# A change to a kernel

A Trainium2 kernel in raw Bass. Each change is traced through the code before it is run; then its result is given, and at the end why.

## The inputs

From the reference program:

~~~python
D_MODEL = 1024
BATCH = 1
SEQ = 512
DEPTH = 1
D_MIX = D_MODEL
D_CONF = D_MIX // 4
D_ATT = D_MIX // 4
D_SC = D_MIX // 4
D_POOL = D_MIX - D_CONF - D_ATT - D_SC
HEAD_DIM = 64
N_ATT_HEADS = D_ATT // HEAD_DIM
CONF_KERNEL = 31
SC_KERNEL = 3
POOL_WINDOWS = (2, 4, 8, 16)
N_POOL_GROUPS = len(POOL_WINDOWS)
POOL_GROUP_DIM = D_POOL // N_POOL_GROUPS
D_FF = 4 * D_MODEL
D_PLE = 256
Q_BLOCK = 128
EPS = 1e-6
SPLITS = (2 * D_CONF, D_ATT, D_ATT, D_ATT, N_ATT_HEADS, D_SC, D_SC, D_SC, D_POOL)
D_IN = sum(SPLITS)
SPLIT_IDX = tuple(int(s) for s in np.cumsum(SPLITS)[:-1])
HQ_A = 8
HKV_A = 2
DH_A = 64
WINDOW = 128
BLOCK_A = 128
H_B = 4
DK_B = 128
DV_B = 256
GK_RANK = 16
GATE_NORMALIZER = 16.0
CHUNK_B = 64
SUB_B = 16
D_FF_2 = 2816
CONV_W = 3
QA_W = HQ_A * DH_A
KVA_W = HKV_A * DH_A
QKB_W = H_B * DK_B
VB_W = H_B * DV_B
SPLITS_2 = (QA_W, KVA_W, KVA_W, QKB_W, QKB_W, VB_W, VB_W, GK_RANK, D_MODEL, D_MODEL)
_drawn_inputs = setup_inputs
def setup_inputs(seed=0):
    out = dict(first_inputs(seed))
    for name, value in second_inputs(seed + 1).items():
        if name != "x":
            out[name + "_2"] = value
    return out
def setup_inputs(seed=0):
    import zlib
    import numpy as np
    out = dict(_drawn_inputs(seed))
    spreads = {}
    factors = {'b_forget': 8.0,
     'conf_ln_g': 3.285,
     'conf_ln_b': 8.0,
     'pool_scale': 2.877,
     'g_ple_pre': 5.432,
     'ln_mix_g_2': 3.074,
     'q_norm_g_2': 8.0,
     'k_norm_g_2': 8.0,
     'sinks_2': 200.0,
     'b_gk_2': 7.726,
     'gla_norm_g_2': 7.176,
     'ln_ffn_g_2': 2.71,
     'conv_b_2': 8.0}
    for name, (base, spread) in spreads.items():
        noise = np.random.default_rng([zlib.crc32(name.encode()), seed]).standard_normal(out[name].shape)
        drawn = base * np.exp(spread * noise) if base else spread * noise
        out[name] = jnp.asarray(drawn.astype(out[name].dtype))
    for name, factor in factors.items():
        out[name] = (out[name] * factor).astype(out[name].dtype)
    return out
~~~

## The kernel

This version passes the check below. Parts that the changes do not touch are left out, as marked.

~~~python
import concourse.bass as bass
from concourse import mybir
from contextlib import ExitStack
import numpy as np
F32 = mybir.dt.float32
F32R = mybir.dt.float32r
I32 = mybir.dt.int32
U32 = mybir.dt.uint32
ACT = mybir.ActivationFunctionType
ALU = mybir.AluOpType
AX = mybir.AxisListType
T = 512
EPS = 1e-6
NEG = -1e30
BIG = 3e38
CH = 8
# ... lines 17 to 24 stand in the diff
WINDOW = 3
def cols(a):
    return slice(0, T) if a is None else slice(T // 2 * a, T // 2 * a + T // 2)
def parts(a):
    return (0, 1) if a is None else (a,)
# ... lines 30 to 32 left out
    at = 0
# ... lines 34 to 81 left out
    def up(self, sem, *event, by=1):
        self.count[sem] = self.count.get(sem, 0) + by
        self.value[event] = (sem, self.count[sem])
        return (self.sems[sem] if self.sems else None), by
    def also(self, event, *other):
        self.value[other] = self.value[event]
# ... lines 88 to 104 left out
    def wait_ge(self, sem, value):
        if sem is not None and self.seen.get(sem.name, 0) < value:
            self.e.wait_ge(sem, value)
            self.seen[sem.name] = value
def unit1(u):
    return 2 * (u // 8) + u % 2, u % 8 // 2
def block(name, r0, c0, nr=128, nc=128):
    return ((0, 0, name, r0, nr, c0, nc),)
# ... lines 113 to 116 left out
        self.id = i
        self.bank = bank
        self.before = before
class Pair:
    def __init__(self, i, s, c, units, f):
        self.id = i
# ... lines 123 to 127 left out
PRODUCT_UNIT = {1: (0, 0), 2: (0, 1), 3: (3, 0), 4: (1, 1), 5: (2, 0), 6: (2, 1), 7: (1, 0)}
UNIT_ENDS = {6: 2, 2: 0, 3: 3, 4: 1}
class Order:
    def __init__(self, sections=()):
        self.found = []
        self.cut = set()
        self.npairs = 0
        self.pair_at = {}
        self.last_plain = {}
# ... lines 137 to 139 left out
        self.pair_units = {}
        starts = {c for c, s in sections}
        c = 0
        while c < NCHUNK:
            if c in starts:
                self.pair_units[c] = {}
                for kind in (2, 0, 3, 1):
                    self.pair_units[c][kind] = len(self.units)
                    self.units.append((kind, c))
                c += 2
            else:
                self.unit_of[c] = len(self.units)
# ... lines 152 to 161 stand in the diff
        for c in range(NCHUNK):
            may = list(range(NRAW)) + ([extra[c]] if c in extra else [])
            b = min(may, key=lambda q: held.get(q, -NRAW + q if q < NRAW else -NRAW - 1))
            self.raw.append(b)
            self.raw_before.append(held.get(b))
            held[b] = c
        self.raw_next = {b: c for c, b in enumerate(self.raw_before) if b is not None}
# ... lines 169 to 172 left out
        self.turn = 0
        self.banks = (0, 1, 2, 3)
# ... lines 175 to 182 left out
    def say(self, *step):
        self.steps.append(step)
# ... lines 185 to 189 left out
    def ring(self):
        i = min((j for j in self.banks if not self.open[j]), key=lambda j: self.closed[j])
        self.open[i] = True
        return self.bank(i)
    def close(self, tile):
        self.open[tile.bank] = False
        self.turn += 1
        self.closed[tile.bank] = self.turn
# ... lines 198 to 205 left out
    def rest(self):
        for k in self.upper:
            kind, c = self.units[k]
# ... lines 209 to 223 left out
        return self.pair_units[c][3] if c in self.pair_units else self.pair_units[c - 1][1]
    def units_before(self, c):
        before = max((q for q in self.pair_units if q < c), default=None)
        return None if before is None else self.pair_units[before][2]
    def align(self):
        if len(self.plan) % CH:
            self.rest()
            self.cut.add(len(self.plan))
            while len(self.plan) % CH:
                self.plan.append(())
# ... lines 234 to 246 left out
    def block(self, tile, spec, x, first, last, rows=128):
        self.say("mm", tile, self.weight(spec), x, first, last, rows)
        self.tick()
    def tile(self, specs, xs):
        t = self.ring()
        for j, (spec, x) in enumerate(zip(specs, xs)):
            self.block(t, spec, x, j == 0, j == len(specs) - 1)
        return t
    def pair(self, s, first, second, f, post):
        c = len(self.plan) // CH
        assert len(self.plan) % CH == 0
        self.found.append((c, s))
        for spec in (first, second):
            for half in (0, 1):
                self.plan.extend(spec[j] for j in range(half, 8, 2))
        p = Pair(self.npairs, s, c, self.pair_units.get(c), f)
        self.npairs += 1
        p.before = self.in_stage.get(s, [None, None])[-2]
        self.in_stage.setdefault(s, [None, None]).append(p)
        for slot, k in enumerate(SLOTS):
            self.tick()
            if slot == 0:
                p.x = self.ring()
            if slot == 1:
                p.z = self.ring()
            if slot == 3:
                p.y = self.ring()
            for at, what, arg in ((1, "s_snap", 1), (2, "s_snap", 5), (3, "s_snap", 6), (4, "s_c11", None),
                                  (5, "s_snap", 7), (6, "s_c12", None)):
                if slot == at:
                    self.say(what, p, arg)
            if slot == 4:
                self.close(p.y)
            if slot == 6:
                self.say("s_c22", p)
                self.close(p.z)
            if slot in (0, 3, 4, 6):
                self.convert(self.converted + 1)
                self.rest()
            self.say("mm_s", p, k)
            self.tick()
        self.beside(post(p))
    def forms(self, s):
        self.say("t_diff", s)
        yield 4
        self.say("t_u", s)
        yield 3
        self.say("t_2", s)
        yield 3
        self.say("t_3", s)
# ... lines 297 to 303 stand in the diff
        ids = []
        def step(t, j):
            if j == 0:
                ids.append(self.weight(tuple((0, n * q, name, 128 * q, 128, c0, n) for q in range(8))))
            self.say("mm_narrow", t, ids[0], kind, n, j)
# ... lines 309 to 365 left out
    def beside(self, g):
        self.sides.append([g, 1])
# ... lines 368 to 380 left out
    def paced(self, *steps):
        def take():
            for step in steps:
                step()
                yield 1
        g = take()
        next(g)
        self.beside(g)
    def finish(self, until=None):
        while self.sides and not (until and until()):
            inside, self.inside = self.inside, False
            self.tick()
            self.inside = inside
# ... lines 394 to 467 left out
    def post(self, n, direct, fill):
        self.sums(n, direct)
        fill[0]()
        b = self.bank(5)
        self.say("spread", n, b)
        fill[1]()
        return lambda m: self.say("residual", n, m, b)
# ... lines 475 to 484 left out
    def head_halves(self, s, post, specs, mid):
# ... lines 486 to 488 left out
        turn = [(got[q], specs[q]) for q in (4, 5, 0, 1, 2, 3)]
        ids = {}
        order = [(j, a) for a in range(2) for j in range(WINDOW)] + [(j, None) for j in range(WINDOW, 8)]
# ... lines 492 to 567 left out
    def mixer1(self, ready):
        fm = lambda c0: column("w_in", c0)
        A = [("A1", j) for j in range(8)]
# ... lines 571 to 640 left out
        def taken(*ms):
# ... lines 642 to 708 left out
    def pooling(self, j):
# ... lines 710 to 714 left out
        yield 2
# ... lines 716 to 735 stand in the diff
            self.say("up_second", p)
            self.close(p.x)
            yield 2
# ... lines 739 to 767 stand in the diff
                self.say("ple_proj", m, t)
                self.close(t)
        proj(range(4))
        add = self.post("p2", 1, [lambda: proj(range(4, 6)), lambda: proj([6])])
        def ready(m):
            add(m)
# ... lines 774 to 785 left out
        def square(m, a=None):
            self.say("square", "p3", m, 8, a)
        def parts_of(a, *ms):
            first = a not in sums_in
# ... lines 790 to 820 left out
    def mixer2(self, post):
        name = "w_in_2"
        A = [("A4", j) for j in range(8)]
        at = lambda n, o=0: COLS2[n][0] + o
# ... lines 825 to 887 left out
            t = self.tile(specs, [("Y2", j) for j in range(4)])
# ... lines 889 to 1059 left out
    def mlp2(self, ready):
        A = [("A5", j) for j in range(8)]
        fa = lambda f: column("w_ffn_in_2", 128 * f)
        fu = lambda f: column("w_ffn_in_2", 2816 + 128 * f)
        self.say("clear4")
        out = self.head("5", ready, [fa(0), fa(1), fu(0), fu(1), fa(2), fu(2)], self.wide(fa(3), "A5"))
        def first(f, t):
            self.say("ffn_a", f, t)
            self.close(t)
        def second(f, t):
            self.say("ffn_u", f, t)
            self.close(t)
        self.paced(lambda: first(0, out[0]), lambda: first(1, out[1]), lambda: second(0, out[2]),
# ... lines 1073 to 1112 stand in the diff
        self.nc = nc
        self.dram = dram
        self.bank = psum
# ... lines 1116 to 1120 left out
        self.WR = f("WR", [128, NRAW, CH * 128])
# ... lines 1122 to 1128 left out
        at = self.at
# ... lines 1130 to 1155 left out
        self.Y1 = at("Y1", 78.5, [128, 8, T])
        self.TR1 = at("TR1", 66.5, [128, 2, T])
# ... lines 1158 to 1176 stand in the diff
        self.TG = at("TG", 4, [128, 8, T])
        self.QS = at("QS", 20, [128, 8, T])
# ... lines 1179 to 1204 left out
        self.MGH = at("MGH", 50, [128, 8, T], F32R)
        self.MGL = at("MGL", 90, [128, 8, T], F32R)
# ... lines 1207 to 1220 stand in the diff
        self.GG4 = at("GG4", 98.25, [128, 2, T])
# ... lines 1222 to 1231 left out
    def at(self, name, kb, shape, dt=F32):
        return self.nc.alloc_sbuf_tensor_at(name, shape, dt, offset=self.base + int(kb * 1024))
# ... lines 1234 to 1246 left out
    def x(self, kind, j):
        h, l = {"A": (self.AH, self.AL), "B1": (self.BH, self.BL), "D1": (self.DH, self.DL), "C1": (self.CHh, self.CLl),
                "F1": (self.FH1, self.FL1), "P1": (self.PH, self.PL), "Y2": (self.YAH, self.YAL),
# ... lines 1250 to 1266 stand in the diff
        j = {5: 1, 6: 2, 7: 3, 4: 4}.get(k)
        if j:
            return tuple(a[:, i, :] for a in self.t_form(s, j))
# ... lines 1270 to 1281 stand in the diff
                "p3": (self.SQ2, self.AC2[:]), "4": (self.SQ3, self.QA2[:, 0, :]), "5": (self.SQ4, self.AC4[:])}[n]
# ... lines 1283 to 1304 left out
    def rbc(self, s):
        return {"1": self.RBC1, "2": self.RBC2, "3": self.RBC2, "4": self.RBC3, "5": self.RBC4}[s]
    def post(self, n):
        return {"p1": (self.Y1, self.TR1), "p2": (self.Y2, self.TR2), "p3": (self.Y2, self.TR2)}[n]
# ... lines 1309 to 1321 left out
def w_source(m, order, k):
    kind, c = order.units[k]
# ... lines 1324 to 1326 left out
def sync_program(e, w, order, at, m):
    d = m.dram
    def load_first():
        e.dma_start(m.H[:, 0:1, :], d["xT"][:, 0:1, :]).then_inc(*at.up("x0", "x", 0, by=16))
        e.dma_start(m.WR[:, 0, FIRST:], d["ws"][0, :, FIRST:]).then_inc(*at.up("w_first1", "w_raw0", 1, by=16))
# ... lines 1332 to 1342 left out
    def w_load(c):
        b, before = order.raw[c], order.raw_before[c]
        if before == 0:
            w.wait_ge(*at("w_hi0", 1))
            w.wait_ge(*at("w_lo0", 1))
        elif before is not None:
# ... lines 1349 to 1355 stand in the diff
        w.wait_ge(*at("forget_c"))
        w.wait_ge(*at("clear1", 4))
        e.dma_start(m.QA1[64:65, :, :], cc).then_inc(*at.up("c_rows", "c_rows", 0, by=16))
        w.wait_ge(*at("forget_n"))
# ... lines 1360 to 1367 stand in the diff
            w.wait_ge(*at("y4", 2, i))
            e.dma_start(d["out"][:, i, :], m.Y4[:, i, :]).then_inc(*at.up(f"out{i % 4}", "out", i, by=16))
    run = {"load_first": load_first, "w_load": w_load, "forget2": forget2, "ple_load": ple_load, "down2": down2}
    for name, *a in order.steps:
        if name in run:
            run[name](*a)
    for i in range(4, 8):
        w.wait_ge(*at("out", i))
def tensor_program(e, w, order, at, m):
    ident, one = m.c("ident"), m.c("one")
    first = [True]
    def weights(i, n=1):
        k, o = order.unit_of[i // CH], (i % CH) * 128
        if k == 0:
            w.wait_ge(*at("w_hi0", int(o >= FIRST)))
            w.wait_ge(*at("w_lo0", int(o >= FIRST)))
        else:
            w.wait_ge(*at("w_hi", k))
            w.wait_ge(*at("w_lo", k))
        return (k, m.WH[:, k % NW, o:o + 128 * n], m.WL[:, k % NW, o:o + 128 * n],
                (i + n) % CH == 0 or i + n in order.cut)
    def mm_s(p, k):
        kind, half = PRODUCT_UNIT[k]
        u = p.units[kind]
        w.wait_ge(*at("w_hi", u))
        w.wait_ge(*at("w_lo", u))
# ... lines 1394 to 1397 left out
        if k in (6, 7, 4, 3):
            w.wait_ge(*at("snap", p.id, {6: 1, 7: 6, 4: 7, 3: 5}[k]))
# ... lines 1400 to 1780 left out
    run = {"mm": mm, "mm_s": mm_s, "mm_half": mm_half, "mm_hi": mm_hi, "mm_lo": mm_lo, "mm_tokens": mm_tokens, "mm_values": mm_values, "mm_narrow": mm_narrow, "warm_first": warm_first, "warm": warm, "sum_parts": sum_parts, "sums": sums, "spread": spread,
# ... lines 1782 to 1789 left out
def scalar_program(e, w, order, at, m):
    def w_hi(k):
        kind, c = order.units[k]
        H = m.WH[:, k % NW, :]
        if kind in (None, 0):
# ... lines 1795 to 1803 left out
    def s_snap(p, k):
# ... lines 1805 to 1812 left out
    def t_u(s):
# ... lines 1814 to 1819 left out
    def t_split(s, j):
# ... lines 1821 to 1837 left out
    def x_hi(s, i, a=None):
# ... lines 1839 to 1844 left out
    def square(n, i, direct, a=None):
# ... lines 1846 to 1880 left out
        e.activation(p, p, ACT.Copy, scale=m.ST1[:, 6 + 3 * u:7 + 3 * u]).then_inc(*at.up("probs1", "probs1", u))
# ... lines 1882 to 1893 left out
    def glu_gate(j, t):
# ... lines 1895 to 1902 left out
    def ln_out(t):
        for j in range(2):
# ... lines 1905 to 1909 left out
            e.activation(m.CHh[:, j, :], m.SG[:, j, :], ACT.Copy).then_inc(*at.up("x_hi", "x_hi", "C1", j))
    def pool_hi(j):
        w.wait_ge(*at("pool_means", j))
        e.activation(m.DH[:, j, :], m.DD[:, j, :], ACT.Copy).then_inc(*at.up("x_hi", "x_hi", "D1", j))
    def sc_h(j, t):
        w.wait_ge(*at("sc_u", j))
        e.activation(m.SC[:, 1, :], m.SU[:, 0:T], ACT.Copy, scale=m.p("w_sc", 3 * j)).then_inc(
            *at.up("sc_first", "sc_tap", j, 0))
    def sc_b(j, t):
        w.wait_ge(*at("sc_y", j))
        e.activation(m.BH[:, 4 + j, :], m.SC[:, 2, :], ACT.Copy).then_inc(*at.up("x_hi", "x_hi", "B1", 4 + j))
    def mix1(i, t, n, a=None):
        if n == 0:
            w.wait_ge(*at("full", t.id))
            e.activation(m.Y1[:, i, :], m.bank[t.bank][:], ACT.Copy).then_inc(*at.up("y1", "y1", 0, i))
            at.also(("y1", 0, i), "read", t.id)
    def ple_in():
        w.wait_ge(*at("ple"))
        e.activation(m.PH[:], m.PR[:], ACT.Copy).then_inc(*at.up("x_hi", "x_hi", "P1", 0))
        at.also(("x_hi", "P1", 0), "x_hi", "P1", 1)
# ... lines 1930 to 1936 stand in the diff
        if f >= 2:
            w.wait_ge(*at("x_lo", "F1", f - 2))
        e.activation(m.UB[:, f % 2, :], m.bank[t.bank][:], ACT.Relu).then_inc(*at.up("relu1", "relu1", f))
# ... lines 1940 to 1946 stand in the diff
        w.wait_ge(*at("s_c22", p.id))
        e.activation(m.snap(p, 2), m.bank[p.x.bank][:, cols(0)], ACT.Copy).then_inc(*at.up("snap", "snap", p.id, 4))
        at.also(("snap", p.id, 4), "read", p.x.id)
    def ple_proj(i, t):
        w.wait_ge(*at("full", t.id))
        e.activation(m.PJ[:, i, :], m.bank[t.bank][:], ACT.Copy).then_inc(*at.up("ple_proj", "ple_proj", i))
# ... lines 1953 to 1957 left out
    def gk_weights():
        w.wait_ge(*at("gku"))
        w.wait_ge(*at("rbc", "4"))
        e.activation(m.GKR[:], m.GKU[:], ACT.Copy).then_inc(*at.up("gk_round", "gk_round"))
    def gk_low(t):
        w.wait_ge(*at("gk_zero"))
        w.wait_ge(*at("gk_low"))
        for r in (64, 0):
            e.activation(m.GX[r:r + 16, :], m.PT2[0:16, 0, :], ACT.Copy).then_inc(*at.up("gk_high", "gk_high"))
    def va_turn(t):
        w.wait_ge(*at("full", t.id))
        e.activation(flat(m.VA2), m.bank[t.bank][:], ACT.Copy).then_inc(*at.up("va", "va"))
# ... lines 1970 to 2051 left out
    def gn_out(hh, eh, t):
        i = 2 * hh + eh
        w.wait_ge(*at("gn_gated", i))
        e.activation(m.YBH[:, i, :], m.G1[:, i, :], ACT.Copy).then_inc(*at.up("x_hi", "x_hi", "Z2", i))
# ... lines 2056 to 2067 left out
    def ya_split(j):
        w.wait_ge(*at("ya", 3))
        e.activation(m.YAH[:, j, :], m.YA[:, j, :], ACT.Copy).then_inc(*at.up("x_hi", "x_hi", "Y2", j))
# ... lines 2071 to 2076 left out
        w.wait_ge(*at("gate_b", i))
        e.activation(g, g, ACT.Sigmoid).then_inc(*at.up("gate_sig", "gb_sig", i))
# ... lines 2079 to 2086 stand in the diff
        w.wait_ge(*at("ffn_a", f))
        if f >= 4:
            w.wait_ge(*at("ffn_u", f - 4))
        e.activation(c, m.AP4[:, s, 2:2 + T], ACT.Identity, scale=m.p("conv_w", 3 * f + 2),
                     bias=m.p("conv_b", f)).then_inc(*at.up("ffn_tap", "ffn_tap", f))
        w.wait_ge(*at("ffn_conv", f))
# ... lines 2093 to 2106 stand in the diff
           "ple_gate": ple_gate, "gk_weights": gk_weights, "gk_low": gk_low, "va_turn": va_turn, "decay1": decay1, "qk_square": qk_square, "qk_rows": qk_rows,
# ... lines 2108 to 2110 left out
           "branch_b": branch_b, "ffn_a": ffn_a, "ffn_u": ffn_u}
# ... lines 2112 to 2114 left out
def vector_program(e, w, order, at, m):
    def w_lo0(p):
        s = (slice(0, FIRST), slice(FIRST, CH * 128))[p]
        w.wait_ge(*at("w_hi0", p))
        e.tensor_tensor(m.WL[:, 0, s], m.WR[:, 0, s], m.WH[:, 0, s].bitcast(F32), ALU.subtract).then_inc(
            *at.up("w_lo", "w_lo0", p))
    def w_lo(k):
        kind, c = order.units[k]
# ... lines 2123 to 2126 left out
        if kind == 3:
            e.tensor_tensor(L[:, 0:512], m.raw(order.raw[c])[:, 512:1024], H[:, 0:512], ALU.subtract).then_inc(
# ... lines 2129 to 2134 stand in the diff
        w.wait_ge(*at("snap", p.id, 1))
        e.tensor_tensor(x, x, m.bank[p.y.bank][:, cols(0)], ALU.add).then_inc(*at.up("s_c", "s_c11", p.id))
        at.also(("s_c11", p.id), "read", p.y.id)
    def s_c12(p, _):
        x = m.snap(p, 1)
        w.wait_ge(*at("s_full", p.id, 3))
        w.wait_ge(*at("snap", p.id, 6))
        e.tensor_tensor(x, x, m.bank[p.z.bank][:, cols(0)], ALU.add).then_inc(*at.up("s_c", "s_c12", p.id))
        at.also(("s_c12", p.id), "read", p.z.id)
    def t_2(s):
        w.wait_ge(*at("t_diff", s))
        w.wait_ge(*at("t_u", s))
# ... lines 2147 to 2149 left out
        ins.then_inc(*at.up("t_raw", "t_2", s))
    def t_3(s):
        w.wait_ge(*at("t_u", s))
# ... lines 2153 to 2155 left out
        ins.then_inc(*at.up("t_raw", "t_3", s))
    def t_4(s):
        w.wait_ge(*at("t_2", s))
# ... lines 2159 to 2161 left out
        ins.then_inc(*at.up("t_raw", "t_4", s))
    def t_split(s, j):
# ... lines 2164 to 2176 left out
    def x_lo(s, i, a=None):
# ... lines 2178 to 2186 left out
        e.tensor_tensor(l, source, h.bitcast(F32), ALU.subtract).then_inc(*at.up("x_lo", "x_lo", kind, j))
# ... lines 2188 to 2206 left out
    def rsqrt_norm(n, t, a):
# ... lines 2208 to 2214 left out
    def rbc(s, t):
        w.wait_ge(*at("full", t.id))
        e.tensor_copy(m.rbc(s)[:], m.bank[t.bank][:]).then_inc(*at.up("rbc", "rbc", s))
        at.also(("rbc", s), "read", t.id)
    def residual(n, i, t, a=None):
# ... lines 2220 to 2236 left out
    def qk1(q, t):
# ... lines 2238 to 2244 left out
                e.scalar_tensor_tensor(o, ps, 0.125, rb, ALU.mult, ALU.mult).then_inc(*at.up("qk1", "qk1", q))
            else:
                e.tensor_tensor(o, ps, rb, ALU.mult).then_inc(*at.up("qk1", "qk1", q))
# ... lines 2248 to 2285 left out
            e.tensor_tensor(l, P, h, ALU.subtract).then_inc(*at.up("x_lo", "x_lo", "B1", q))
# ... lines 2287 to 2290 left out
    def glu_gate(j, t):
        w.wait_ge(*at("full", t.id))
        w.wait_ge(*at("rbc", "1"))
        e.tensor_tensor(m.SG[:, j, :], m.bank[t.bank][:], m.RBC1[:], ALU.mult).then_inc(*at.up("glu_gate", "glu_gate", j))
# ... lines 2295 to 2360 left out
    def sc_taps(j):
        a = m.SC[:, 1, :]
        for q in (1, 2):
            w.wait_ge(*at("sc_tap", j, q - 1))
            e.scalar_tensor_tensor(a, m.SU[:, q:q + T], m.p("w_sc", 3 * j + q), a, ALU.mult, ALU.add).then_inc(
                *at.up("sc_conv", "sc_tap", j, q))
    def sc_b(j, t):
        w.wait_ge(*at("full", t.id))
        w.wait_ge(*at("sc_scaled", j))
        if j:
            w.wait_ge(*at("x_lo", "B1", 4))
        e.tensor_tensor(m.SC[:, 2, :], m.bank[t.bank][:], m.SC[:, 1, :], ALU.mult).then_inc(*at.up("sc_y", "sc_y", j))
        at.also(("sc_y", j), "read", t.id)
    def mix1(i, t, n, a=None):
        if n:
# ... lines 2376 to 2379 left out
            e.tensor_tensor(y, y, m.bank[t.bank][:, k], ALU.add).then_inc(
                *at.up(f"y1_{n}", *(("y1", n, i) if a is None else ("summand", "p1", i, a))))
            at.also(("y1", n, i) if a is None else ("summand", "p1", i, a), "read", t.id)
    def ple_in():
        w.wait_ge(*at("x_hi", "P1", 0))
        e.tensor_tensor(m.PL[:], m.PR[:], m.PH[:].bitcast(F32), ALU.subtract).then_inc(*at.up("x_lo", "x_lo", "P1", 0))
# ... lines 2386 to 2388 left out
    def up_split(f):
        low("F1", f, m.UB[:, f % 2, :])
    def up1(f, t):
        x = m.UB[:, f % 2, :]
        w.wait_ge(*at("relu1", f))
# ... lines 2394 to 2400 stand in the diff
        w.wait_ge(*at("snap", p.id, 4))
        w.wait_ge(*at("s_c22", p.id))
        w.wait_ge(*at("x_lo", "F1", f - 2))
        relu_squared(m.UB[:, f % 2, :], m.snap(p, 2, 2)).then_inc(*at.up("up1", "up1", f))
        at.also(("up1", f), "sn_free", p.id)
    def up_first(p):
        f = p.f
        w.wait_ge(*at("s_c11", p.id))
        w.wait_ge(*at("s_c12", p.id))
        w.wait_ge(*at("x_lo", "F1", f - 2))
        relu_squared(m.UB[:, f % 2, :], m.snap(p, 0, 2)).then_inc(*at.up("up1", "up1", f))
    def down1(i, t, g, a=None):
# ... lines 2413 to 2415 left out
        if a is None:
            at.also(("full", t.id), "down1", g, i)
        if g == 0:
            e.tensor_copy(y, P).then_inc(*at.up("y2", "y2", g, i, b))
        else:
            w.wait_ge(*at("y2", g - 1, i))
# ... lines 2422 to 2428 stand in the diff
            at.both(a, "summand", "p2", i)
    def ple_gate(i, t, a):
        k, b = cols(a), parts(a)[0]
        w.wait_ge(*at("full", t.id))
        w.wait_ge(*at("rbc", "3"))
# ... lines 2434 to 2436 left out
    def ple_gated(i, a):
# ... lines 2438 to 2442 left out
        e.tensor_tensor(m.Y2[:, i, k], m.PJ[:, i, k], m.TG[:, i, k], ALU.mult).then_inc(
            *at.up("ple_gated", "summand", "p3", i, b))
        at.both(a, "summand", "p3", i)
    def ple_sum(i):
        if i == 5:
            w.wait_ge(*at("square", "p3", 4))
            w.wait_ge(*at("square", "p3", 5))
            e.tensor_tensor(m.QS[:, 4, :], m.QS[:, 4, :], m.QS[:, 5, :], ALU.add).then_inc(
                *at.up("ple_sum_last", "ple_sum", i))
    def scaled(o, t, s):
        w.wait_ge(*at("full", t.id))
        w.wait_ge(*at("rbc", s))
# ... lines 2455 to 2571 left out
    def lv_put(lv, q, t):
# ... lines 2573 to 2575 left out
        if lv == 1:
            w.wait_ge(*at("at_clear"))
            A = m.AT[:, q, :].rearrange("p (n c i) -> p n c i", n=4, i=32)
# ... lines 2579 to 2660 left out
    def gate_b(i, t):
        if i >= 4:
            w.wait_ge(*at("x_lo", "M2", i - 4))
# ... lines 2664 to 2667 left out
    def branch_b(i, t):
# ... lines 2669 to 2675 left out
        e.tensor_tensor(g, g, m.MG[:, i, :], ALU.add).then_inc(*at.up("branch_b", "merged", i))
        low("M2", i, g)
    def mix2(i, t):
        h = m.H[:, i, :]
        w.wait_ge(*at("full", t.id))
        e.tensor_tensor(h, h, m.bank[t.bank][:], ALU.add).then_inc(*at.up("h", "h", "5", i, 0))
        at.both(None, "h", "5", i)
        at.also(("h", "5", i), "read", t.id)
    def ffn_a(f, t):
        s = f % 4
        a, c = m.AP4[:, s, :], m.SS4[:, s, :]
        w.wait_ge(*at("full", t.id))
        w.wait_ge(*at("rbc", "5"))
        if f >= 4:
            w.wait_ge(*at("ffn_conv", f - 4))
        else:
            w.wait_ge(*at("clear4", s))
# ... lines 2693 to 2705 stand in the diff
        w.wait_ge(*at("ffn_tap", f))
        e.scalar_tensor_tensor(c, a[:, 1:1 + T], m.p("conv_w", 3 * f + 1), c, ALU.mult, ALU.add).then_inc(
            *at.up("ffn_conv", "ffn_mid", f))
        w.wait_ge(*at("ffn_mid", f))
        e.scalar_tensor_tensor(c, a[:, 0:T], m.p("conv_w", 3 * f), c, ALU.mult, ALU.add).then_inc(
            *at.up("ffn_conv", "ffn_conv", f))
    def ffn_u(f, t):
        g = m.GG4[:, f % 2, :]
        w.wait_ge(*at("full", t.id))
        w.wait_ge(*at("ffn_silu", f))
        if f >= 2:
            w.wait_ge(*at("x_lo", "F2", f - 2))
        e.tensor_tensor(g, m.bank[t.bank][:], m.SS4[:, f % 4, :], ALU.mult).then_inc(*at.up("ffn_u", "ffn_u", f))
# ... lines 2719 to 2734 stand in the diff
        y, o = m.Y4[:, i, :], m.OT4[:, i % 2, :]
        P = m.bank[t.bank][:]
        w.wait_ge(*at("full", t.id))
        at.also(("full", t.id), "down2", n, i)
# ... lines 2739 to 2741 left out
        elif n == 1:
            w.wait_ge(*at("y4", 0, i))
            e.tensor_tensor(y, y, P, ALU.add).then_inc(*at.up("y4", "y4_sum", i))
            at.also(("y4_sum", i), "read", t.id)
            w.wait_ge(*at("y4_sum", i))
            e.tensor_tensor(y, y, m.RBC4[:], ALU.mult).then_inc(*at.up("y4", "y4_scaled", i))
            w.wait_ge(*at("y4_scaled", i))
            e.tensor_tensor(y, y, m.H[:, i, :], ALU.add).then_inc(*at.up("y4", "y4", 1, i))
        else:
            e.tensor_tensor(o, P, m.RBC4[:], ALU.mult).then_inc(*at.up("y4", "y4_last", i))
            at.also(("y4_last", i), "read", t.id)
# ... lines 2753 to 2761 stand in the diff
           "pool_lo": pool_lo, "sc_c": sc_c, "sc_h": sc_h, "sc_taps": sc_taps, "sc_b": sc_b, "mix1": mix1, "ple_in": ple_in, "up1": up1,
           "down1": down1, "ple_gate": ple_gate, "ple_gated": ple_gated, "ple_sum": ple_sum, "qk2": qk2, "gk_rest": gk_rest, "gk_low": gk_low, "gk_split": gk_split, "va_in": va_in,
# ... lines 2764 to 2772 left out
def gpsimd_program(e, w, order, at, m):
    before = [None]
    def turn():
        if before[0] is not None:
            w.wait_ge(*at(*before[0]))
    def did(*event):
        before[0] = event
    def w_lo_pool(k):
# ... lines 2781 to 2783 left out
        turn()
# ... lines 2785 to 2814 stand in the diff
                w.wait_ge(*at("h", s, i, b))
        x = m.H[:, :, :].rearrange("p (i q) t -> p i q t", q=2)[:, :, 0, :]
        turn()
# ... lines 2818 to 2833 stand in the diff
        AC = m.sq(n)[1][:, cols(a)]
# ... lines 2835 to 2837 left out
        turn()
        e.tensor_tensor(AC, AC, m.square(n, i)[:, cols(a)], ALU.add).then_inc(
# ... lines 2840 to 2842 left out
    def residual(n, i, t, a=None):
# ... lines 2844 to 2848 left out
        e.tensor_tensor(m.H[:, i, :], m.H[:, i, :], m.post(n)[1][:, i % 2, :], ALU.add).then_inc(
# ... lines 2850 to 2852 left out
    def ple_sum(i):
# ... lines 2854 to 2859 left out
        e.tensor_tensor(AC, AC, m.QS[:, i, :], ALU.add).then_inc(*at.up("ple_sum", "ple_sum", i))
        did("ple_sum", i)
    def ple_gated(i, a):
# ... lines 2863 to 2871 left out
    def clear1():
# ... lines 2873 to 2877 left out
    def glu_gate(j, t):
# ... lines 2879 to 2935 left out
    def ple_in():
# ... lines 2937 to 2989 left out
    def gn_square(hh):
# ... lines 2991 to 2993 left out
        e.tensor_tensor(a, a, m.gn_squares(hh)[:, 1, :], ALU.add).then_inc(*at.up("gn_squares", "gn_squares", hh))
        did("gn_squares", hh)
    def gn_out(hh, eh, t):
# ... lines 2997 to 3002 left out
        did("gn_gated", i)
    def clear4():
        for s in range(4):
            for i in range(8):
                w.wait_ge(*at("h", "5", i))
# ... lines 3008 to 3014 stand in the diff
    for name, *a in order.steps:
        if name in run:
            run[name](*a)
def build(nc, dram):
    with ExitStack() as ctx:
        psum = [ctx.enter_context(nc.psum_tensor(f"P{i}", [128, T], F32)) for i in range(8)]
        first = Order()
        first.program()
        order = Order(first.found)
        order.program()
        m = Memory(nc, dram, psum)
        at = Tally()
# ... lines 3027 to 3034 left out
        at.sems = {n: ctx.enter_context(nc.semaphore("s_" + n)) for n in at.count}
        at.count = {}
# ... lines 3037 to 3053 left out
def kernel(**inputs):
# ... lines 3055 to 3069 left out
    ws = np.zeros((NCHUNK, 128, CH * 128), np.float32)
# ... lines 3071 to 3103 left out
~~~

## The check

Each version is built for the chip and then run in the instruction-level simulator with its race detector on. The run must end, and the outputs must be finite and agree with the reference within bounds. A version can fail by a data race, a semaphore race, a deadlock, NaN or inf, wrong values, a read of memory that it has not written, or a refusal by the build. The simulator fills memory that was never written with NaN and refuses most reads of bytes that still belong to an earlier tile.

## Change 1, to the kernel above

~~~diff
--- before.py
+++ after.py
@@ -17,8 +17,9 @@
 NRAW = 3
 FIRST = 256
 NW = 4
-NBLK = 1872
-FS = 10
+NBLK = 1866
+FS = 12
+DOWN = ((0, 6), (6, 12), (12, 18), (18, 24), (24, 32))
 SUMS = 1
 NCHUNK = (NBLK + CH - 1) // CH
 GATED_POOL = (0, 2)
@@ -152,10 +153,8 @@
                 self.units.append((None, c))
                 c += 1
         extra = {}
-        for s, buffer in (("2", NRAW), ("5", NRAW + 1)):
-            mine = [c for c, at in sections if at == s]
-            if mine:
-                extra.update((c, buffer) for c in range(mine[0], mine[-1] + 2))
+        if sections:
+            extra.update((c, NRAW) for c in range(sections[0][0], sections[-1][0] + 2))
         self.raw = []
         self.raw_before = []
         held = {}
@@ -297,7 +296,7 @@
         yield 3
         self.say("t_4", s)
         yield 3
-        for j in (1, 2, 3):
+        for j in (1, 2, 3, 4):
             self.say("t_split", s, j)
             yield 3
     def narrow(self, name, c0, n, kind):
@@ -716,20 +715,17 @@
         self.say("pool_lo", j)
         self.done.add(("pooled", j))
     def mlp1(self, post):
-        self.say("ple_load")
         A = [("A2", j) for j in range(8)]
         fu = lambda f: column("w_up", 128 * f)
         def up(f, t):
             self.say("up1", f, t)
             self.close(t)
         out = self.head_halves("2", post, [fu(f) for f in range(6)], self.wide(fu(6), "A2"))
-        self.say("ple_in")
         self.paced(*(lambda f=f: up(f, out[f]) for f in range(7)))
-        for f in range(7, 10):
-            t = self.tile(fu(f), A)
-            up(f, t)
+        self.beside(self.forms("2"))
+        t = self.tile(fu(7), A)
+        up(7, t)
         self.last_plain["2"] = t
-        self.beside(self.forms("2"))
         def post(p):
             f = p.f
             self.say("up_first", p)
@@ -739,29 +735,37 @@
             self.say("up_split", f)
             yield 2
             self.say("up_split", f + 1)
-        def pairs(fs):
-            for f in fs[::2]:
-                self.pair("2", fu(f), fu(f + 1), f, post)
-        def down(g):
+        def down(g, first, pairs_at):
+            taken = 0
+            f0, f1 = DOWN[g]
             for m in range(8):
-                t = self.tile([block("w_down", 128 * f, 128 * m) for f in range(8 * g, 8 * g + 8)],
-                              [("F1", f) for f in range(8 * g, 8 * g + 8)])
+                t = self.ring()
+                for f in range(f0, f1):
+                    if taken in pairs_at:
+                        if g == 0 and taken == 24:
+                            self.finish()
+                            self.banks = (0, 1, 2, 3, 6, 7)
+                            self.align()
+                        q = first + 2 * pairs_at.index(taken)
+                        self.pair("2", fu(q), fu(q + 1), q, post)
+                    self.block(t, block("w_down", 128 * f, 128 * m), ("F1", f), f == f0, f == f1 - 1)
+                    taken += 1
                 self.say("down1", m, t, g)
                 self.close(t)
-                if g == 3:
+                if g == len(DOWN) - 1:
                     self.say("square", "p2", m, 1)
-        down(0)
+            if taken in pairs_at:
+                q = first + 2 * pairs_at.index(taken)
+                self.pair("2", fu(q), fu(q + 1), q, post)
+        down(0, 8, (24, 48))
+        for g in (1, 2, 3):
+            down(g, 6 * g + 6, (16, 32, 48))
+        self.pair("2", fu(30), fu(31), 30, post)
+        self.say("ple_load")
         self.finish()
-        self.banks = (0, 1, 2, 3, 6, 7)
-        self.say("t_split", "2", 4)
-        self.align()
-        pairs(range(10, 18))
-        down(1)
-        pairs(range(18, 26))
-        down(2)
-        pairs(range(26, 32))
         self.banks = (0, 1, 2, 3)
-        down(3)
+        self.paced(lambda: None, lambda: None, lambda: None, lambda: self.say("ple_in"))
+        down(4, None, ())
         def proj(ms):
             for m in ms:
                 t = self.tile([block("w_ple_proj", 128 * j, 128 * m) for j in range(2)], [("P1", j) for j in range(2)])
@@ -1073,40 +1077,20 @@
                    lambda: second(1, out[3]), lambda: first(2, out[4]), lambda: second(2, out[5]),
                    lambda: first(3, out[6]))
         second(3, self.tile(fu(3), A))
-        self.beside(self.forms("5"))
-        for f in (4, 5):
-            first(f, self.tile(fa(f), A))
-            t = self.tile(fu(f), A)
-            second(f, t)
-        self.last_plain["5"] = t
-        self.finish()
-        self.banks = (0, 1, 2, 3, 6, 7)
-        self.say("t_split", "5", 4)
-        self.align()
-        def post(p):
-            f = p.f
-            self.say("ffn_first", p)
-            yield 2
-            self.say("ffn_taps", f)
-            yield 3
-            self.say("ffn_second", p)
-            self.close(p.x)
-            yield 2
-            self.say("ffn_split", f)
         def pairs(fs):
             for f in fs:
-                self.pair("5", fa(f), fu(f), f, post)
+                first(f, self.tile(fa(f), A))
+                second(f, self.tile(fu(f), A))
         def down(fs, n):
             for m in range(8):
                 t = self.tile([block("w_ffn_out_2", 128 * f, 128 * m) for f in fs], [("F2", f) for f in fs])
-                self.finish()
                 self.say("down2", m, t, n)
                 self.close(t)
-        pairs(range(6, 10))
+        pairs(range(4, 8))
+        pairs(range(8, 16))
         down(range(0, 8), 0)
-        pairs(range(10, 18))
+        pairs(range(16, 22))
         down(range(8, 16), 1)
-        pairs(range(18, 22))
         down(range(16, 22), 2)
 class Memory:
     def __init__(self, nc, dram, psum):
@@ -1158,19 +1142,19 @@
         self.RBC2 = at("RBC2", 0, [128, T])
         self.R2 = at("R2", 2, [128, T])
         self.FH1 = at("FH", 4, [128, FS, T], F32R)
-        self.FL1 = at("FL", 24, [128, FS, T], F32R)
-        self.TH1 = at("TH", 44, [128, 3, 4, T // 2], F32R)
-        self.TL1 = at("TL", 56, [128, 3, 4, T // 2], F32R)
-        self.TW1 = at("TW", 56, [128, 3, 4, T // 2])
-        self.PJ = at("PJ", 44, [128, 8, T])
-        self.Y2 = at("Y2", 68, [128, 8, T])
-        self.WS1 = at("WS", 84, [128, 2, 512])
+        self.FL1 = at("FL", 28, [128, FS, T], F32R)
+        self.TH1 = at("TH", 52, [128, 3, 4, T // 2], F32R)
+        self.TL1 = at("TL", 64, [128, 3, 4, T // 2], F32R)
+        self.TW1 = at("TW", 64, [128, 3, 4, T // 2])
+        self.PJ = at("PJ", 52, [128, 8, T])
+        self.PH = at("PH", 68, [128, 2, T], F32R)
+        self.PL = at("PL", 72, [128, 2, T], F32R)
+        self.Y2 = at("Y2", 76, [128, 8, T])
+        self.WS1 = at("WS", 92, [128, 2, 512])
+        self.PR = at("PR", 92, [128, 2, T])
+        self.UB = at("UB", 96, [128, 2, T])
         self.SN1 = at("SN", 104, [128, 2, 4, T // 2])
         self.WX1 = at("WX", 114, [128, CH * 128])
-        self.UB = at("UB", 88, [128, 2, T])
-        self.PH = at("PH", 92, [128, 2, T], F32R)
-        self.PL = at("PL", 96, [128, 2, T], F32R)
-        self.PR = at("PR", 100, [128, 2, T])
         self.SQ2 = at("SQ2", 104, [128, 2, T])
         self.TR2 = at("TR2", 108, [128, 2, T])
         self.AC2 = at("AC2", 112, [128, T])
@@ -1207,14 +1191,8 @@
         self.GA = at("GA", 78, [128, 2, T])
         self.GB = at("GB", 66, [128, 4, T])
         self.RBC4 = at("RBC4", 0, [128, T])
-        self.FH2 = at("FH2", 2, [128, FS, T], F32R)
-        self.FL2 = at("FL2", 22, [128, FS, T], F32R)
-        self.TH2 = at("TH2", 42, [128, 3, 4, T // 2], F32R)
-        self.TL2 = at("TL2", 54, [128, 3, 4, T // 2], F32R)
-        self.TW2 = at("TW2", 54, [128, 3, 4, T // 2])
-        self.WS2 = at("WS2", 102.25, [128, 2, 512])
-        self.SN2 = at("SN2", 106.25, [128, 2, 4, T // 2])
-        self.WX2 = at("WX2", 114.25, [128, CH * 128])
+        self.FH2 = at("FH2", 2, [128, 16, T], F32R)
+        self.FL2 = at("FL2", 34, [128, 16, T], F32R)
         self.Y4 = at("Y4", 66, [128, 8, T])
         self.AP4 = at("AP4", 82, [128, 4, 2 + T])
         self.SS4 = at("SS4", 90.25, [128, 4, T])
@@ -1250,17 +1228,17 @@
                 "Z2": (self.YBH, self.YBL), "M2": (self.MGH, self.MGL), "F2": (self.FH2, self.FL2)}[
                     "A" if kind[0] == "A" else kind]
         if kind in ("F1", "F2"):
-            j = j % FS
+            j = j % (FS if kind == "F1" else 16)
         return h[:, j, :], l[:, j, :]
     def raw(self, b):
-        return self.WR[:, b, :] if b < NRAW else (self.WX1, self.WX2)[b - NRAW][:]
+        return self.WR[:, b, :] if b < NRAW else self.WX1[:]
     def t_raw(self, s, j):
         if j < 4:
-            return (self.TW1 if s == "2" else self.TW2)[:, j - 1, :, :]
+            return self.TW1[:, j - 1, :, :]
         return self.sn(s)[:, 1, :, :]
     def t_form(self, s, j):
         if j < 4:
-            h, l = (self.TH1, self.TL1) if s == "2" else (self.TH2, self.TL2)
+            h, l = self.TH1, self.TL1
             return h[:, j - 1, :, :], l[:, j - 1, :, :]
         return tuple(a[:, :, :].rearrange("p (i q) t -> p i q t", q=2)[:, :, 0, T // 2:] for a in (self.AH, self.AL))
     def form(self, s, k, i):
@@ -1270,12 +1248,12 @@
         q, b = {1: (0, 0), 2: (1, 0), 3: (1, 1)}[k]
         return tuple(a[:, 2 * i + q, cols(b)] for a in (self.AH, self.AL))
     def sn(self, s):
-        return self.SN1 if s == "2" else self.SN2
+        return self.SN1
     def snap(self, p, j, n=1):
         x = self.sn(p.s)[:, p.id % 2, j:j + n, :]
         return x.rearrange("p a b -> p (a b)")
     def ws(self, s):
-        return self.WS1 if s == "2" else self.WS2
+        return self.WS1
     def sq(self, n):
         return {"1": (self.SQ1, self.DD[:, 0, :]), "p1": (self.SQ1, self.DD[:, 0, :]),
                 "2": (self.SQ2, self.AC2[:]), "p2": (self.SQ2, self.AC2[:]), "3": (self.SQ2, self.AC2[:]),
@@ -1349,7 +1327,7 @@
             w.wait_ge(*at("w_hi", order.last_unit(before)))
             w.wait_ge(*at("w_lo", order.last_unit(before)))
         elif b >= NRAW:
-            w.wait_ge(*at("rbc", "25"[b - NRAW]))
+            w.wait_ge(*at("rbc", "2"))
         e.dma_start(m.raw(b), d["ws"][c]).then_inc(*at.up(f"w_raw{b}", "w_raw", c, by=16))
     def forget2():
         cc, cn = m.FX[:, 2, :], m.FX[:, 3, :]
@@ -1360,8 +1338,7 @@
         w.wait_ge(*at("clear1", 5))
         e.dma_start(m.KA1[65:66, :, :], cn).then_inc(*at.up("n_rows", "c_rows", 1, by=16))
     def ple_load():
-        for q in range(8):
-            w.wait_ge(*at("x_lo", "B1", q))
+        w.wait_ge(*at("s_full", order.npairs - 1, 4))
         e.dma_start(m.PR[:], d["pT"]).then_inc(*at.up("ple", "ple", by=16))
     def down2(i, t, n):
         if n == 2:
@@ -1930,7 +1907,7 @@
     def up_split(f):
         w.wait_ge(*at("up1", f))
         if f >= FS:
-            w.wait_ge(*at("down1", (f - FS) // 8, 7))
+            w.wait_ge(*at("down1", (f - FS) // 6, 7))
         e.activation(m.FH1[:, f % FS, :], m.UB[:, f % 2, :], ACT.Copy).then_inc(*at.up("x_hi", "x_hi", "F1", f))
     def up1(f, t):
         w.wait_ge(*at("full", t.id))
@@ -1940,7 +1917,7 @@
         at.also(("relu1", f), "read", t.id)
         if f:
             up_split(f - 1)
-        if f == FS - 1:
+        if f == 7:
             up_split(f)
     def up_second(p):
         w.wait_ge(*at("s_full", p.id, 4))
@@ -2079,8 +2056,6 @@
     def branch_b(i, t):
         w.wait_ge(*at("merged", i))
         e.activation(m.x("M2", i)[0], m.GB[:, i % 4, :], ACT.Copy).then_inc(*at.up("x_hi", "x_hi", "M2", i))
-    def ffn_taps(f):
-        ffn_a(f, None)
     def ffn_a(f, t):
         s = f % 4
         c = m.SS4[:, s, :]
@@ -2093,14 +2068,12 @@
         e.activation(c, c, ACT.Silu).then_inc(*at.up("ffn_silu", "ffn_silu", f))
     def ffn_split(f):
         w.wait_ge(*at("ffn_u", f))
-        if f >= 6:
-            w.wait_ge(*at("ffn_u2", f))
-        if f >= FS:
-            w.wait_ge(*at("down2", (f - FS) // 8, 7))
+        if f >= 16:
+            w.wait_ge(*at("down2", 0, 7))
         e.activation(m.FH2[:, f % FS, :], m.GG4[:, f % 2, :], ACT.Copy).then_inc(*at.up("x_hi", "x_hi", "F2", f))
     def ffn_u(f, t):
         ffn_split(f)
-    run = {"s_snap": s_snap, "up_second": up_second, "t_u": t_u, "t_split": t_split, "up_split": up_split, "ffn_taps": ffn_taps, "ffn_split": ffn_split,
+    run = {"s_snap": s_snap, "up_second": up_second, "t_u": t_u, "t_split": t_split, "up_split": up_split,
            "load_first": load_first, "w_hi0": w_hi0, "w_hi": w_hi, "x_hi": x_hi, "square": square, "v1": v1, "forget1": forget1, "forget2": forget2, "exp1": exp1, "scale1": scale1,
            "turned1": turned1, "split1": split1, "glu_gate": glu_gate, "ln_square": ln_square, "ln_out": ln_out,
            "pool_hi": pool_hi, "sc_h": sc_h, "sc_b": sc_b, "mix1": mix1, "ple_in": ple_in, "up1": up1, "ple_proj": ple_proj,
@@ -2129,6 +2102,28 @@
                 *at.up("w_lo", "w_lo", k))
         else:
             e.tensor_tensor(L, w_source(m, order, k), H, ALU.subtract).then_inc(*at.up("w_lo", "w_lo", k))
+    def s_add(c, j):
+        s = dict(order.found)[c]
+        x, y, z = m.raw(order.raw[c]), m.raw(order.raw[c + 1]), m.ws(s)
+        a11, a12, a21, a22, s1, s2 = x[:, 0:512], x[:, 512:1024], y[:, 0:512], y[:, 512:1024], z[:, 0, :], z[:, 1, :]
+        if j == 1:
+            w.wait_ge(*at("w_raw", c + 1))
+            w.wait_ge(*at("rbc", s))
+            if order.units_before(c) is not None:
+                w.wait_ge(*at("w_lo", order.units_before(c)))
+        elif j < 4:
+            w.wait_ge(*at("w_raw", c))
+            w.wait_ge(*at("s_add", c, 1))
+        else:
+            w.wait_ge(*at("s_add", c, 2))
+            w.wait_ge(*at("w_lo", order.pair_units[c][0]))
+        o, p, q, how = ((s1, a21, a22, ALU.add), (s2, a11, s1, ALU.subtract), (a21, a21, a11, ALU.subtract),
+                        (a12, a12, s2, ALU.add))[j - 1]
+        e.tensor_tensor(o, p, q, how).then_inc(*at.up("s_add", "s_add", c, j))
+    def s_c22(p):
+        x = m.snap(p, 3)
+        w.wait_ge(*at("snap", p.id, 7))
+        e.tensor_tensor(x, x, m.snap(p, 2), ALU.add).then_inc(*at.up("s_c22", "s_c22", p.id))
     def s_c11(p, _):
         x = m.snap(p, 0)
         w.wait_ge(*at("s_full", p.id, 2))
@@ -2394,7 +2389,7 @@
         e.tensor_tensor(x, x, x, ALU.mult).then_inc(*at.up("up1", "up1", f))
         if f:
             up_split(f - 1)
-        if f == FS - 1:
+        if f == 7:
             up_split(f)
     def up_second(p):
         f = p.f + 1
@@ -2422,7 +2417,7 @@
             e.tensor_tensor(y, y, P, ALU.add).then_inc(*at.up("y2", "y2", g, i, b))
         at.also(("y2", g, i, b), "read", t.id)
         at.both(a, "y2", g, i)
-        if g == 3:
+        if g == len(DOWN) - 1:
             w.wait_ge(*at("y2", g, i, b))
             w.wait_ge(*at("r2"))
             e.tensor_tensor(y, y, m.R2[:, cols(a)], ALU.mult).then_inc(*at.up("y2", "summand", "p2", i, b))
@@ -2693,13 +2688,6 @@
         e.tensor_tensor(a[:, 2:2 + T], m.bank[t.bank][:], m.RBC4[:], ALU.mult).then_inc(*at.up("ffn_a", "ffn_a", f))
         at.also(("ffn_a", f), "read", t.id)
         ffn_taps(f)
-    def ffn_first(p):
-        f = p.f
-        w.wait_ge(*at("s_c11", p.id))
-        w.wait_ge(*at("s_c12", p.id))
-        w.wait_ge(*at("ffn_conv", f - 4))
-        e.tensor_tensor(m.AP4[:, f % 4, 2:2 + T], m.snap(p, 0, 2), m.RBC4[:], ALU.mult).then_inc(
-            *at.up("ffn_a", "ffn_a", f))
     def ffn_taps(f):
         s = f % 4
         a, c = m.AP4[:, s, :], m.SS4[:, s, :]
@@ -2719,16 +2707,8 @@
         at.also(("ffn_u", f), "read", t.id)
         if f:
             ffn_split(f - 1)
-        if f == 5:
+        if f == 21:
             ffn_split(f)
-    def ffn_second(p):
-        f, b = p.f, cols(0)
-        w.wait_ge(*at("s_full", p.id, 4))
-        w.wait_ge(*at("ffn_silu", f))
-        w.wait_ge(*at("x_lo", "F2", f - 2))
-        e.tensor_tensor(m.GG4[:, f % 2, b], m.bank[p.x.bank][:, b], m.SS4[:, f % 4, b], ALU.mult).then_inc(
-            *at.up("ffn_u", "ffn_u", f))
-        at.also(("ffn_u", f), "read", p.x.id)
     def ffn_split(f):
         low("F2", f, m.GG4[:, f % 2, :])
     def down2(i, t, n):
@@ -2753,9 +2733,8 @@
             w.wait_ge(*at("y4_last", i))
             w.wait_ge(*at("y4", 1, i))
             e.tensor_tensor(y, y, o, ALU.add).then_inc(*at.up("y4", "y4", 2, i))
-    run = {"s_c11": s_c11, "s_c12": s_c12, "t_2": t_2, "t_3": t_3, "t_4": t_4, "t_split": t_split, "up_split": up_split,
-           "up_second": up_second, "up_first": up_first, "ffn_first": ffn_first, "ffn_taps": ffn_taps,
-           "ffn_second": ffn_second, "ffn_split": ffn_split, "w_lo0": w_lo0, "w_lo": w_lo, "x_lo": x_lo, "rsqrt_norm": rsqrt_norm, "rbc": rbc, "residual": residual, "qk1": qk1,
+    run = {"s_add": s_add, "s_c22": s_c22, "s_c11": s_c11, "s_c12": s_c12, "t_2": t_2, "t_3": t_3, "t_4": t_4, "t_split": t_split, "up_split": up_split,
+           "up_second": up_second, "up_first": up_first, "w_lo0": w_lo0, "w_lo": w_lo, "x_lo": x_lo, "rsqrt_norm": rsqrt_norm, "rbc": rbc, "residual": residual, "qk1": qk1,
            "forget_in": forget_in, "forget0": forget0, "forget2": forget2, "mask1": mask1, "scale1": scale1,
            "split1": split1, "glu_gate": glu_gate, "glu": glu, "dwconv": dwconv, "ln_mean": ln_mean,
            "ln_center": ln_center, "ln_var": ln_var, "ln_out": ln_out, "pool_in": pool_in,
@@ -2785,30 +2764,6 @@
         e.tensor_tensor(m.WL[:, k % NW, :], w_source(m, order, k), m.WH[:, k % NW, :].bitcast(F32),
                         ALU.subtract).then_inc(*at.up("w_lo_pool", "w_lo", k))
         did("w_lo", k)
-    def s_add(c, j):
-        s = dict(order.found)[c]
-        x, y, z = m.raw(order.raw[c]), m.raw(order.raw[c + 1]), m.ws(s)
-        a11, a12, a21, a22, s1, s2 = x[:, 0:512], x[:, 512:1024], y[:, 0:512], y[:, 512:1024], z[:, 0, :], z[:, 1, :]
-        if j == 1:
-            w.wait_ge(*at("w_raw", c + 1))
-            w.wait_ge(*at("rbc", s))
-            if order.units_before(c) is not None:
-                w.wait_ge(*at("w_lo", order.units_before(c)))
-        elif j < 4:
-            w.wait_ge(*at("w_raw", c))
-        else:
-            w.wait_ge(*at("w_lo", order.pair_units[c][0]))
-        turn()
-        o, p, q, how = ((s1, a21, a22, ALU.add), (s2, a11, s1, ALU.subtract), (a21, a21, a11, ALU.subtract),
-                        (a12, a12, s2, ALU.add))[j - 1]
-        e.tensor_tensor(o, p, q, how).then_inc(*at.up("s_add", "s_add", c, j))
-        did("s_add", c, j)
-    def s_c22(p):
-        x = m.snap(p, 3)
-        w.wait_ge(*at("snap", p.id, 7))
-        turn()
-        e.tensor_tensor(x, x, m.snap(p, 2), ALU.add).then_inc(*at.up("s_c22", "s_c22", p.id))
-        did("s_c22", p.id)
     def t_diff(s):
         for i in range(0, 8, 2):
             for b in range(2):
@@ -2818,16 +2773,6 @@
         e.tensor_tensor(m.t_raw(s, 1), x[:, :, cols(1)], x[:, :, cols(0)], ALU.subtract).then_inc(
             *at.up("t_diff", "t_diff", s))
         did("t_diff", s)
-    def ffn_second(p):
-        f, b = p.f, cols(1)
-        w.wait_ge(*at("s_c22", p.id))
-        w.wait_ge(*at("ffn_silu", f))
-        w.wait_ge(*at("x_lo", "F2", f - 2))
-        turn()
-        e.tensor_tensor(m.GG4[:, f % 2, b], m.snap(p, 3), m.SS4[:, f % 4, b], ALU.mult).then_inc(
-            *at.up("ffn_u2", "ffn_u2", f))
-        at.also(("ffn_u2", f), "sn_free", p.id)
-        did("ffn_u2", f)
     def square(n, i, direct, a=None):
         if i == 0 or i >= 8 - direct:
             return
@@ -3008,7 +2953,7 @@
             turn()
             e.memset(m.AP4[:, s, 0:2], 0.0).then_inc(*at.up("clear4", "clear4", s))
             did("clear4", s)
-    run = {"s_add": s_add, "s_c22": s_c22, "t_diff": t_diff, "ffn_second": ffn_second, "w_lo_pool": w_lo_pool, "square": square, "residual": residual, "ple_gated": ple_gated, "ple_sum": ple_sum, "clear1": clear1, "glu_gate": glu_gate,
+    run = {"t_diff": t_diff, "w_lo_pool": w_lo_pool, "square": square, "residual": residual, "ple_gated": ple_gated, "ple_sum": ple_sum, "clear1": clear1, "glu_gate": glu_gate,
            "pool_sums": pool_sums, "pool_means": pool_means, "rsq": rsq, "sc_taps": sc_taps, "sc_b": sc_b, "ple_in": ple_in, "gk_weights": gk_weights, "lv_clear": lv_clear,
            "lv_ref": lv_ref, "lv_scale": lv_scale, "st_scale0": st_scale0, "gn_square": gn_square, "gn_out": gn_out,
            "clear4": clear4}
~~~

### Trace

1. Hunks in order.
 - Constants: FS 10→12, NBLK 1872→1866, a new `DOWN` table, `WX1` as the only extra raw buffer.
 - `forms` now also issues t_split 4.
 - `mlp1`: pairs start at f=8 and sit inside the `down` groups; `ple_load`/`ple_in` move late; banks 6 and 7 open at taken 24.
 - `mlp2`: pairs are removed, plain tiles are used for f=4..21, and `finish` before `down2` goes.
 - Memory: FH/FL grow to 12 slots; TH, TL, TW, PJ, PH, PL, Y2, WS, PR, UB move; FH2/FL2 get 16 slots at 2 and 34 KiB; TH2, TL2, TW2, WS2, SN2, WX2 go.
 - `x()`: F1 modulo FS, F2 modulo 16.
 - sync: raw wait on rbc "2", `ple_load` wait on s_full.
 - scalar: up_split //6, ffn_split threshold 16.
 - vector: s_add and s_c22 move here from Pool; `ffn_split` closes at f=21.
 - gpsimd: s_add, s_c22, ffn_second removed.

2. Block alignment in `mlp1`. `pair` asserts `len(self.plan) % CH == 0`. Group 0 has 6 blocks for each of 8 m, 48 in all. At taken 24 `self.align()` runs before the pair; 24 blocks follow, and the second pair comes at taken 48. A pair adds 16 blocks. Groups 1 to 3 pair at 16, 32 and 48, all multiples of 8. The assert holds throughout. NBLK falls by 6; the total cannot be formed because other stages' plans and the padding depend on omitted lines.

3. F1 ring. f=12 goes to slot 0 and waits `down1, (12-12)//6 = 0`; f=0 lies in group 0 (0..5). f=19 goes to slot 7, whose old tenant f=7 is in group 1; (19-12)//6 = 1. f=31 has tenant f=19, group 3; 19//6 = 3. Could this deadlock, with a pair needing a group behind it? Pairs f=12..17 sit in group 1 and wait for group 0, which is complete in PE order. Pairs 18..23 sit in group 2 and wait for group 1. Pairs 30 and 31 come after group 3. The printed dependencies have no cycle. F1 reads use `j % FS` and the write uses `f % FS`, so these agree.

4. `mlp1` memory. In KiB: FH 4–28, FL 28–52, TH 52–64, TL/TW 64–76, Y2 76–92, WS 92–96, UB 96–100, SN 104–112, AC2 112–114, WX1 114–118. These do not overlap. PH/PL at 68–76 alias TL1, and PR at 92–96 aliases WS1. PR is loaded after `at("s_full", order.npairs - 1, 4)`, and the PH writer waits `at("ple")`. Product 4 is also the one that releases x in `up_second`. The slot order itself is omitted, so whether it is the last product is not shown.

5. s_add and s_c22 on VectorE. On Pool each had a `turn()` before it. j=2 reads s1, made by j=1; the new code adds `w.wait_ge(*at("s_add", c, 1))`. j=4 reads s2 and waits `at("s_add", c, 2)`. j=3 overwrites a21, which j=1 read, and also waits on j=1. The Trainium skill's VectorE page says the pipeline drain does not make a same-engine read-after-write safe and a semaphore does; these waits supply it. s_c22 waits snap 7, and snap 2 was written by the same ScalarE queue for product 6. The operands are all SBUF, two inputs each, legal for VectorE.

6. `mlp2` F2 buffers. The memory hunk makes 16 slots, and `x` reads `j % (FS if kind == "F1" else 16)`. The unchanged scalar line is `e.activation(m.FH2[:, f % FS, :], m.GG4[:, f % 2, :], ACT.Copy)`, with FS now 12. Do writer and reader agree? For f=0..11 both give f. For f=12 the writer gives slot 0 and `x` gives slot 12. f=13, 14, 15 write 1, 2, 3 while reads go to 13, 14, 15. f=16 writes 4 and is read at 0; f=21 writes 9 and is read at 5. They disagree for ten of the 22 blocks.

7. First consequence. Slots 12..15 of FH2, at 26–34 KiB, have no writer under that name: slots written are f % 12, never above 11. Down 1 passes `("F2", 12)` and so on as operands, so TensorE reads what earlier tiles left there. The region held QS (20–36 KiB) among others, so the bytes are probably not NaN. The body of `low` is omitted; if it takes its high half from `x`, VectorE reads slot 12 too, right after f=12.

8. Second consequence. The issue order is f=8..15, then `down(range(0, 8), 0)`. That first tile reads FH2 slots 0..7 for f=0..7. ACT writes f=13, 14, 15 into slots 1, 2, 3. The guard `if f >= 16: w.wait_ge(*at("down2", 0, 7))` does not apply to them. So is anything else ordering these?

9. Follow f=15. ACT's write waits `ffn_u` 15, which needs `full` of the fu(15) tile. PE then issues the first down tile. With four banks the last four tiles are fa14, fu14, fa15, fu15, and `ring` takes the longest-closed bank, fa14's, so PE waits at most for `ffn_a` 14 to have read it. VectorE runs ffn_u 14, ffn_a 15 and ffn_u 15 only after that. The operand's F2 events are those of f=0..7, passed long before. With six banks the wait is on an older tile still. So the PE read of slot 3 and the ACT write of f=15 into slot 3 have no order between them. The same holds for f=14 and slot 2.

10. Is f=12 ordered? `ffn_split(12)` on VectorE sits in ffn_u 13, before ffn_a 14. If `low` waits for x_hi 12, slot 0 is ordered before the down read, but holds the wrong block. The same hazard comes again at f=20 and f=21, which write slots 8 and 9 while down 1 reads f=8 and 9 there, with the first bank freed by ffn_a 20.

11. Remaining places. The removed `finish` in `down` only drained side work; the paced steps are out long before. The vector closing split at f=21 matches the last tile, and `ffn_u2` waits vanish together with their producer. FL2 slots 8..15 lie over MGH (50–66 KiB). Its last readers are the mix2 matmuls, and F2 needs rbc "5", which needs all of h "5".

12. Weighing. The slot mismatch is certain and would also ruin the values: 0..3 overwritten. The unordered ACT write against the PE read in down 0 exists on every schedule, and the race detector meets it before any output is compared. The read of slots 12..15 could instead be refused as another tile's data; those bytes were written earlier, so a NaN is unlikely. The forecast is a data race on FH2, with a stale-tile read next.

Verdict before the run: it fails with a data race (chance of passing: 3 in 100).

### Result

The version read memory that it had not written, or went out of bounds.

~~~text
RuntimeError: Attempt to read data for sbuf tensor FH2_139 (id: 96) accessed memory that's potentially conflicting with
  - YBH_131 (line 1211, 
~~~

## Trying a fix

Steps 6 and 7 found this fault. The refused read is of FH2_139, and the conflicting tile YBH_131 belongs to line 1211; the cut message gives no slot or reader. The ScalarE write must use modulus 16, as `x` and the FH2 allocation already do.

~~~diff
--- before.py
+++ after.py
@@ -2071,5 +2071,5 @@
         if f >= 16:
             w.wait_ge(*at("down2", 0, 7))
-        e.activation(m.FH2[:, f % FS, :], m.GG4[:, f % 2, :], ACT.Copy).then_inc(*at.up("x_hi", "x_hi", "F2", f))
+        e.activation(m.FH2[:, f % 16, :], m.GG4[:, f % 2, :], ACT.Copy).then_inc(*at.up("x_hi", "x_hi", "F2", f))
     def ffn_u(f, t):
         ffn_split(f)
~~~

Blocks 0 to 15 get separate slots, so 12 to 15 are written before they are read, and 14 and 15 no longer race with down group 0. Blocks 16 to 21 reuse slots 0 to 5, guarded by `down2` 0, 7; down group 1 reads 8 to 15. No allocation or semaphore count changes. The remaining risk is a later fault or an omitted index that still uses FS, but the printed waits and space agree, so a pass is likely. Chance of passing: 88 in 100.

The patched version passed the check.

The run confirms that with modulus 16 on the write the refused read is gone, and that no other fault stops the check. It does not show which instruction made that read, or what step 9's race alone would have done; the patched version was not run on a chip. The patch cures the fault, adds no wait and gives up no part of the change. The printed lines show no other FH2 index to mend.

## Why change 1 failed

The rule comes from the check: most reads of bytes that still belong to an earlier tile are refused. The code supplies the arithmetic of the two indices. Before the change, writer and reader of FH2 both took their index modulo the same `FS`, so every block was read from the slot it was written to.

By that arithmetic a chip would be harmed as well: the high halves of ten blocks, f=12 to 21, would be read from the wrong place, and f=12 to 15 are written over slots 0 to 3, which down group 0 reads for f=0 to 3, giving wrong values.

The trace in hindsight. Step 12 went wrong: "the race detector meets it before any output is compared". That compares the race with the output check, not with the read of unwritten slots that step 7 had found. Step 7 itself placed a possible VectorE read of slot 12 "right after f=12". In the printed issue order, `pairs(range(8, 16))` comes before `down(range(0, 8), 0)`, and by step 10 the split of f=12 comes before `ffn_a` 14, so with four banks that read, if `low` takes its high half from `x`, would precede the race. Step 12 did name the refusal ("refused as another tile's data") but put it second without ordering it against the race.

Step 7 named QS "among others" as an earlier holder of the region; the message names YBH. Steps 6 and 7 hold. Step 5 seems to misname a product: `s_c12` waits for snap 6 and then works on `m.snap(p, 1)`, so the second operand of `s_c22`, `m.snap(p, 2)`, is more likely from product 5. That snap is also issued before snap 7, so the conclusion of step 5 stands.

The race of steps 8 to 10 was not seen in a run of its own. The patched version does not have it: f=14 and 15 get slots of their own, and f=20 and 21 go to slots 4 and 5 behind `w.wait_ge(*at("down2", 0, 7))`.

To carry over. When one buffer of a shared ring constant gets its own depth, check every index expression on that buffer, writer and reader alike. When a mismatch yields several faults, rank them by issue order, counting a read of slots no write reaches as a failure in itself.
